# A change to a kernel

A Trainium2 kernel in Tile. Each change is traced through the code before it is run; then its result is given, and at the end why.

## The inputs

From the reference program:

~~~python
D_MODEL = 1024
BATCH = 1
SEQ = 256
DEPTH = 2
N_MIXERS = 2
N_A = (DEPTH + 1) // N_MIXERS
N_B = DEPTH // N_MIXERS
S5_WIDTH = D_MODEL
S5_GROUP = 16
S5_GROUPS = S5_WIDTH // S5_GROUP
S5_STATE = 64
S5_CHUNK = 128
S5_DT_MIN = 1e-3
S5_DT_MAX = 1e-1
N_HEADS = 8
HEAD_DIM = D_MODEL // N_HEADS
ATTN_WIDTH = N_HEADS * HEAD_DIM
MOBA_BLOCK = 256
MOBA_TOPK = 3
Q_BLOCK = 128
ROPE_THETA = 500000.0
ROT_DIM = HEAD_DIM // 4
D_FF = 2816
MACARON_WEIGHT = 0.5
EPS = 1e-6
kernel_name = 'hybrid_s5_moba_macaron'
_drawn_inputs = setup_inputs
def setup_inputs(seed: int = 0) -> dict:
    key = jax.random.key(seed)
    ks = jax.random.split(key, 24)
    f32 = jnp.float32
    nrm = lambda k, shape, scale: jax.random.normal(k, shape, f32) * scale
    x = nrm(ks[0], (BATCH, SEQ, D_MODEL), 1.0)
    ffn_norm = 1.0 + nrm(ks[1], (DEPTH, 2, D_MODEL), 0.02)
    ffn_w_gate = nrm(ks[2], (DEPTH, 2, D_MODEL, D_FF), D_MODEL ** -0.5)
    ffn_w_up = nrm(ks[3], (DEPTH, 2, D_MODEL, D_FF), D_MODEL ** -0.5)
    ffn_w_down = nrm(ks[4], (DEPTH, 2, D_FF, D_MODEL), D_FF ** -0.5)
    mix_norm = 1.0 + nrm(ks[5], (DEPTH, D_MODEL), 0.02)
    s5_w_in = nrm(ks[6], (N_A, D_MODEL, S5_WIDTH), D_MODEL ** -0.5)
    s5_a_re = -0.5 + nrm(ks[7], (N_A, S5_GROUPS, S5_STATE), 0.01)
    s5_a_im = math.pi * jnp.arange(S5_STATE, dtype=f32)[None, None, :] + nrm(ks[8], (N_A, S5_GROUPS, S5_STATE), 0.01)
    s5_log_dt = jax.random.uniform(ks[9], (N_A, S5_GROUPS), f32, math.log(S5_DT_MIN), math.log(S5_DT_MAX))
    s5_b_re = nrm(ks[10], (N_A, S5_GROUPS, S5_STATE, S5_GROUP), (2 * S5_GROUP) ** -0.5)
    s5_b_im = nrm(ks[11], (N_A, S5_GROUPS, S5_STATE, S5_GROUP), (2 * S5_GROUP) ** -0.5)
    s5_c_re = nrm(ks[12], (N_A, S5_GROUPS, S5_GROUP, S5_STATE), S5_STATE ** -0.5)
    s5_c_im = nrm(ks[13], (N_A, S5_GROUPS, S5_GROUP, S5_STATE), S5_STATE ** -0.5)
    s5_d = nrm(ks[14], (N_A, S5_WIDTH), 1.0)
    s5_w_glu = nrm(ks[15], (N_A, S5_WIDTH, S5_WIDTH), S5_WIDTH ** -0.5)
    s5_w_out = nrm(ks[16], (N_A, S5_WIDTH, D_MODEL), S5_WIDTH ** -0.5)
    moba_w_qkv = nrm(ks[17], (N_B, D_MODEL, 3 * ATTN_WIDTH), D_MODEL ** -0.5)
    moba_q_norm = 1.0 + nrm(ks[18], (N_B, HEAD_DIM), 0.02)
    moba_k_norm = 1.0 + nrm(ks[19], (N_B, HEAD_DIM), 0.02)
    moba_w_out = nrm(ks[20], (N_B, ATTN_WIDTH, D_MODEL), ATTN_WIDTH ** -0.5)
    return {'x': x, 'ffn_norm': ffn_norm, 'ffn_w_gate': ffn_w_gate, 'ffn_w_up': ffn_w_up,
            'ffn_w_down': ffn_w_down, 'mix_norm': mix_norm, 's5_w_in': s5_w_in,
            's5_a_re': s5_a_re, 's5_a_im': s5_a_im, 's5_log_dt': s5_log_dt,
            's5_b_re': s5_b_re, 's5_b_im': s5_b_im, 's5_c_re': s5_c_re, 's5_c_im': s5_c_im,
            's5_d': s5_d, 's5_w_glu': s5_w_glu, 's5_w_out': s5_w_out,
            'moba_w_qkv': moba_w_qkv, 'moba_q_norm': moba_q_norm, 'moba_k_norm': moba_k_norm,
            'moba_w_out': moba_w_out}
def setup_inputs(seed=0):
    import zlib
    import numpy as np
    out = dict(_drawn_inputs(seed))
    spreads = {}
    factors = {'ffn_norm': 3.451,
     'mix_norm': 5.563,
     's5_a_re': 8.0,
     's5_b_re': 2.82,
     's5_b_im': 2.855,
     's5_c_re': 2.825,
     's5_c_im': 2.855,
     'moba_q_norm': 8.0,
     'moba_k_norm': 8.0}
    for name, (base, spread) in spreads.items():
        noise = np.random.default_rng([zlib.crc32(name.encode()), seed]).standard_normal(out[name].shape)
        drawn = base * np.exp(spread * noise) if base else spread * noise
        out[name] = __import__('jax').numpy.asarray(drawn.astype(out[name].dtype))
    for name, factor in factors.items():
        out[name] = (out[name] * factor).astype(out[name].dtype)
    return out
~~~

## The kernel

This version passes the check below. Parts that the changes do not touch are left out, as marked.

~~~python
import math
from contextlib import ExitStack
import numpy as np
import concourse.bass as bass
import concourse.tile as tile
from concourse import mybir
from concourse._compat import with_exitstack
F32 = mybir.dt.float32
F32R = mybir.dt.float32r
AF = mybir.ActivationFunctionType
OP = mybir.AluOpType
AX = mybir.AxisListType
D = 1024
SEQ = 256
DFF = 2816
NJ = DFF // 256
HEADS = 8
EPS = 1e-6
RAW = 3
HB = 9
NEG = -3.0e38
TWO_PI = 2.0 * math.pi
MAGIC = 12582912.0
FIRST, STEP, OFF = 20, 10, (0, 5, 6, 7, 11, 0, 7, 9)
class Stream:
    def __init__(self, nc, units, raw_pool, hl_pool):
        self.nc, self.units, self.rp, self.hp = nc, units, raw_pool, hl_pool
        self.raw = {}
        self.freed = set()
        self.nd = 0
        self.halves = []
        self.first = {}
        for u in range(len(units)):
            self.first[u] = len(self.halves)
            self.halves += [(u, 0), (u, 1)]
        self.hl = {}
        self.slots = list(range(HB))
        self.ns = 0
        self.dmas()
    def dmas(self):
        while self.nd < len(self.units) and (self.nd < RAW or self.nd - RAW in self.freed):
            t = self.rp.tile([128, 2048], F32, name="raw", tag="raw", bufs=RAW)
            self.units[self.nd][1](t)
            self.raw[self.nd] = t
            self.nd += 1
    def free_raw(self, u):
        self.freed.add(u)
        self.dmas()
    def can(self):
        return self.ns < len(self.halves) and self.halves[self.ns][0] < self.nd and bool(self.slots)
    def split(self):
        nc = self.nc
        u, i = self.halves[self.ns]
        slot = self.slots.pop(0)
        r = self.raw[u][:, i * 1024:(i + 1) * 1024]
        hi = self.hp.tile([128, 1024], F32R, name="whi", tag=f"whi{slot}", bufs=1)
        lo = self.hp.tile([128, 1024], F32R, name="wlo", tag=f"wlo{slot}", bufs=1)
        gains = self.units[u][2]
        if gains is None:
            nc.scalar.activation(hi, r, AF.Copy)
            nc.vector.tensor_tensor(lo, r, hi.bitcast(F32), op=OP.subtract)
        else:
            for a in range(2):
                c = slice(a * 512, a * 512 + 512)
                g = self.gT[:, gains + 2 * i + a:gains + 2 * i + a + 1]
                nc.scalar.activation(hi[:, c], r[:, c], AF.Identity, scale=g)
                nc.vector.scalar_tensor_tensor(lo[:, c], r[:, c], g, hi[:, c].bitcast(F32),
                                               op0=OP.mult, op1=OP.subtract)
        self.hl[self.ns] = (hi, lo, slot)
        self.ns += 1
        if i == 1:
            self.free_raw(u)
    def pump(self, n=1):
        while n > 0 and self.can():
            self.split()
            n -= 1
    def get(self, u, i):
        s = self.first[u] + i
        while self.ns <= s:
            assert self.can(), (s, self.ns, self.nd)
            self.split()
        return self.hl[s][:2]
    def release(self, u, i):
        s = self.first[u] + i
        self.slots.append(self.hl.pop(s)[2])
@with_exitstack
def trunk_kernel(ctx: ExitStack, tc, x, ffn_norm, ffn_w_gate, ffn_w_up, ffn_w_down, mix_norm,
                 s5_w_in, s5_a_re, s5_a_im, s5_log_dt, s5_b_re, s5_b_im, s5_c_re, s5_c_im, s5_d,
                 s5_w_glu, s5_w_out, moba_w_qkv, moba_q_norm, moba_k_norm, moba_w_out,
                 consts, out, phases=("f00", "s5", "f01", "f10", "moba", "f11")):
    nc = tc.nc
    ctx.enter_context(tc.manual_schedule())
    cp = ctx.enter_context(tc.tile_pool(name="const", bufs=1))
    rp = ctx.enter_context(tc.tile_pool(name="raws", bufs=RAW))
    hp = ctx.enter_context(tc.tile_pool(name="hl", bufs=HB))
    xp = ctx.enter_context(tc.tile_pool(name="xt", bufs=1))
    sp = ctx.enter_context(tc.tile_pool(name="small", bufs=2))
    pp = ctx.enter_context(tc.tile_pool(name="ps", bufs=1, space=bass.MemoryType.PSUM))
    dp = ctx.enter_context(tc.tile_pool(name="scratch", bufs=1, space=bass.MemoryType.DRAM))
    def psM():
        return pp.tile([128, 512], F32, name="pM", tag="M", bufs=2)
    def psR():
        return pp.tile([128, 512], F32, name="pR", tag="R", bufs=2)
    def psA(i):
        return pp.tile([128, 512], F32, name=f"pA{i}", tag=f"A{i}", bufs=1)
    mm = nc.tensor.matmul
    NB = 8
    EW = 3 * 4 * 65
    dA = [dp.tile([128, 1024], F32, name=f"dA_{b}") for b in range(NB)]
    dE = [dp.tile([128, EW], F32, name=f"dE_{b}") for b in range(NB)]
    dB = [dp.tile([128, 1536], F32, name=f"dB_{b}") for b in range(NB)]
    units = []
    where = {}
    GAIN = {"f00": 0, "f01": 8, "f10": 16, "f11": 24, "s5": 32, "moba": 40}
    def add(key, load, gains=None):
        where[key] = len(units)
        units.append((key, load, gains))
    def ld_gu(l, i, j, a, step=4):
        def f(t):
            v = t.rearrange("p (k c) -> p k c", c=512)
            cs = slice(j * 256, (j + 1) * 256)
            for k in range(0, 4, step):
                r = slice(a * 512 + k * 128, a * 512 + (k + step) * 128)
                for o, w in ((0, ffn_w_gate), (256, ffn_w_up)):
                    nc.sync.dma_start(v[:, k:k + step, o:o + 256],
                                      w[l, i, r, cs].rearrange("(k p) c -> p k c", p=128))
        return f
    def ld_rows(w, r0):
        def f(t):
            nc.sync.dma_start(t.rearrange("p (k c) -> p k c", c=1024),
                              w[r0:r0 + 256, :].rearrange("(k p) c -> p k c", p=128))
        return f
    def ld_cols(w, r0, c0):
        def f(t):
            nc.sync.dma_start(t.rearrange("p (k c) -> p k c", c=512),
                              w[r0:r0 + 512, c0:c0 + 512].rearrange("(k p) c -> p k c", p=128))
        return f
    def ffn_units(tag, l, i):
        for j in range(NJ):
            add((tag, "g", j, 0), ld_gu(l, i, j, 0, 4 if units else 2), GAIN[tag])
            add((tag, "g", j, 1), ld_gu(l, i, j, 1), GAIN[tag] + 4)
            add((tag, "d", j), ld_rows(ffn_w_down[l, i], j * 256))
    def s5_units():
        for nh in range(2):
            for a in range(2):
                add(("win", nh, a), ld_cols(s5_w_in[0], a * 512, nh * 512), GAIN["s5"] + 4 * a)
        for b in range(4):
            add(("glu", b), ld_rows(s5_w_glu[0], b * 256))
        for b in range(4):
            add(("so", b), ld_rows(s5_w_out[0], b * 256))
    QKV = [("k", 0), ("q", 0), ("k", 1), ("q", 1), ("v", 0), ("v", 1)]
    QOFF = {"q": 0, "k": 1024, "v": 2048}
    def moba_units():
        for kind, hh in QKV:
            for a in range(2):
                add((kind, hh, a), ld_cols(moba_w_qkv[0], a * 512, QOFF[kind] + hh * 512), GAIN["moba"] + 4 * a)
        for b in range(4):
            add(("mo", b), ld_rows(moba_w_out[0], b * 256))
    for ph in phases:
        if ph[0] == "f":
            ffn_units(ph, int(ph[1]), int(ph[2]))
        elif ph == "s5":
            s5_units()
        else:
            moba_units()
    ones = cp.tile([128, 128], F32, name="ones")
    nc.gpsimd.memset(ones, 1.0)
    def warm(func):
        w = sp.tile([128, 1], F32, name="warm", tag="warm", bufs=1)
        nc.scalar.activation(w, ones[:, 0:1], func)
    warm(AF.Exp)
    cst = cp.tile([128, 320], F32, name="cst")
    ident = cst[:, 0:128]
    cmask = cst[:, 128:256]
    cosT = cst[:, 256:288].rearrange("p (t f) -> p t f", t=2)
    sinT = cst[:, 288:320].rearrange("p (t f) -> p t f", t=2)
    nc.scalar.dma_start(cst, consts)
    gn = cp.tile([48, 128], F32, name="gn")
    nc.scalar.dma_start(gn[0:32], ffn_norm.rearrange("l i (k p) -> (l i k) p", p=128))
    nc.scalar.dma_start(gn[32:48], mix_norm.rearrange("l (k p) -> (l k) p", p=128))
    h = [cp.tile([128, D], F32, name=f"h{t}") for t in range(2)]
    def ld_x(t):
        nc.sync.dma_start(h[t], bass.AP(tensor=x.tensor, offset=x.offset + t * 128 * D,
                                        ap=[[D, 4], [4 * D, 32], [1, D]]))
    ld_x(0)
    ld_x(1)
    if "s5" in phases:
        tstack = ExitStack()
        tabp = tstack.enter_context(tc.tile_pool(name="tab", bufs=1))
        scn = tabp.tile([32, 2, 128], F32, name="scn")
        ldt = tabp.tile([32, 2], F32, name="ldt")
        dnat = tabp.tile([32, 32], F32, name="dnat")
        nc.gpsimd.dma_start(ldt, s5_log_dt[0].rearrange("(q g) -> q g", g=2))
        nc.gpsimd.dma_start(scn[:, 0, :], s5_a_re[0].rearrange("(q g) p -> q (g p)", g=2))
        nc.gpsimd.dma_start(scn[:, 1, :], s5_a_im[0].rearrange("(q g) p -> q (g p)", g=2))
        nc.gpsimd.dma_start(dnat, s5_d[0].rearrange("(q c) -> q c", c=32))
    st = Stream(nc, units, rp, hp)
    gT = cp.tile([128, 48], F32, name="gT")
    st.gT = gT
    def gains():
        ps = psR()
        nc.tensor.transpose(ps[:, 0:48], gn, ident[0:48, 0:48])
        nc.vector.tensor_copy(gT, ps[:, 0:48])
    X = {}
    Rr = {}
    def rsq(o, v, n):
        e = sp.tile([128, n], F32, name="rs_e", tag=f"rs_e{n}", bufs=2)
        nc.gpsimd.tensor_tensor(o, v, nhalf[:, 0:n], op=OP.pow)
        nc.gpsimd.tensor_tensor(e, o, o, op=OP.mult)
        nc.gpsimd.tensor_tensor(e, e, v, op=OP.mult)
        nc.gpsimd.tensor_scalar(e, e, -0.5, 1.5, op0=OP.mult, op1=OP.add)
        nc.gpsimd.tensor_tensor(o, o, e, op=OP.mult)
    nhalf = cp.tile([128, 8], F32, name="nhalf")
    nc.gpsimd.memset(nhalf, -0.5)
    SS = {}
    def prep(t, n, ph, sq=True):
        if (ph, "x") not in X:
            X.clear()
            X[ph, "x"] = True
            X["h"] = xp.tile([128, 8, 256], F32R, name="xh")
            X["l"] = xp.tile([128, 8, 256], F32R, name="xl")
        hh = h[t][:, n * 512:(n + 1) * 512]
        ps = psR()
        pv = ps.rearrange("p (k c) -> p k c", c=128)
# ... lines 225 to 231 left out
    def squares(t, n):
        if n == 0:
            SS[t] = sp.tile([128, 2], F32, name="ss", tag="ss", bufs=4)
        hh = h[t][:, n * 512:(n + 1) * 512]
        sq = sp.tile([128, 512], mybir.dt.bfloat16, name="sq", tag="sq", bufs=1)
        nc.scalar.activation(sq, hh, AF.Square, accum_out=SS[t][:, n:n + 1])
        if n == 1:
            v = sp.tile([128, 1], F32, name="ms", tag="ms", bufs=4)
            nc.gpsimd.tensor_tensor(v, SS[t][:, 0:1], SS[t][:, 1:2], op=OP.add)
            nc.gpsimd.tensor_scalar(v, v, 1.0 / D, EPS, op0=OP.mult, op1=OP.add)
            r = sp.tile([128, 1], F32, name="rr", tag="rr", bufs=4)
            rsq(r, v, 1)
            Rr[t] = r
    def diag_of_r():
        for t in range(2):
            Rr["diag", t] = sp.tile([128, 128], F32, name="rdiag", tag="rdiag", bufs=2)
            nc.vector.tensor_scalar(Rr["diag", t], ident, Rr[t], None, op0=OP.mult)
    def rows_of_r():
        ps = psR()
        for t in range(2):
            mm(ps[:, t * 128:(t + 1) * 128], ones, Rr["diag", t], start=True, stop=True)
        Rr["row"] = sp.tile([128, 256], F32, name="rrow", tag="rrow", bufs=1)
        nc.vector.tensor_copy(Rr["row"], ps[:, 0:256])
    def finish(t, n, acc, scale):
        hh = h[t][:, n * 512:(n + 1) * 512]
        nc.vector.scalar_tensor_tensor(hh, acc, scale, hh, op0=OP.mult, op1=OP.add)
# ... lines 258 to 273 left out
    def entry_hooks(ph):
        return {2: [lambda: prep(1, 1, ph)]}
    def mm3(o, xh, xl, wh, wl, start, stop):
        mm(o, xh, wh, start=start, stop=False)
        mm(o, xh, wl, start=False, stop=False)
        mm(o, xl, wh, start=False, stop=stop)
# ... lines 280 to 293 left out
    def bank_mm(acc, t, n, lh, ll, u, kks, first, last):
        for kk in kks:
            wh, wl = st.get(u, kk)
            c = slice(n * 512, n * 512 + 512)
            mm3(acc[2 * t + n], lh[:, kk, t * 128:t * 128 + 128], ll[:, kk, t * 128:t * 128 + 128],
                wh[:, c], wl[:, c], first and kk == kks[0], last and kk == kks[-1])
    def store(t, n):
        hh = h[t][:, n * 512:(n + 1) * 512]
        nc.sync.dma_start(bass.AP(tensor=out.tensor, offset=out.offset + t * 128 * D + n * 512,
                                  ap=[[D, 4], [4 * D, 32], [1, 512]]), hh)
    def ffn(tag, nxt, entry, fill):
        V = nc.vector
        with tc.tile_pool(name="ffn_" + tag, bufs=2) as fp:
            acc = [None] * 4
            AT = {}
# ... lines 309 to 329 left out
            def act(j, f, ps):
                gr = fp.tile([128, 2, 256], F32, name="gr", bufs=2)
                V.tensor_tensor(gr, ps.rearrange("p (i c) -> p i c", i=2),
                                Rr["row"][:, None, :].to_broadcast([128, 2, 256]), op=OP.mult)
                sg = fp.tile([128, 256], F32, name="sg", bufs=1)
# ... lines 335 to 337 left out
                a = fp.tile([128, 256], F32, name="act", bufs=1)
                V.tensor_tensor(a, gr[:, 1, :], sg, op=OP.mult)
                if f == 0:
                    AT[j] = [fp.tile([128, 2, 256], F32R, name=n, bufs=2) for n in ("ah", "al")]
# ... lines 342 to 344 left out
            def dn(j, f):
                u = where[tag, "d", j]
                for t in range(2):
                    for n in range(2):
                        if j == 0 and f == 0:
                            acc[2 * t + n] = psA(2 * t + n)
                        bank_mm(acc, t, n, *AT[j], u, [f], j == 0 and f == 0, False)
                    if t == 1:
                        st.release(u, f)
                    st.pump()
            L = NJ - 1
            fills = {1: [fill], 2: [fill], 4: [fill], 6: [fill]}
            for j in range(NJ):
                if j == 0:
                    p0 = gu(0, 0, entry)
                    p1 = gu(0, 1, {2: [diag_of_r], 3: [lambda: warm(AF.Silu)], 4: [rows_of_r, lambda: act(0, 0, p0)]})
                    act(0, 1, p1)
                    continue
# ... lines 363 to 369 left out
            def part(j, f):
                return lambda t, n: bank_mm(acc, t, n, *AT[j], where[tag, "d", j], [f], False, (j, f) == (L, 1))
            boundary(nxt, [part(L - 1, 1), part(L, 0), part(L, 1)], acc, 0.5)
            st.release(where[tag, "d", L - 1], 1)
            for i in range(2):
                st.release(where[tag, "d", L], i)
    def tables(tp):
        V, P = nc.vector, nc.gpsimd
        def T(name, *shape):
            return tp.tile([128] + list(shape), F32, name=name)
        def tt(o, a, b, op, eng=V):
            eng.tensor_tensor(o, a, b, op=op)
        def ts(o, a, s1, s2, op0, op1, eng=V):
            if op1 is None:
                eng.tensor_scalar(o, a, s1, None, op0=op0)
            else:
                eng.tensor_scalar(o, a, s1, s2, op0=op0, op1=op1)
        MP = [[T(f"mp{i}{k}", 4, 4, 2, 16) for i in range(2)] for k in range(2)]
        CPD = [T(f"cpd{k}", 2, 4, 2, 16) for k in range(2)]
# ... lines 389 to 393 left out
        dts = tp.tile([32, 2], F32, name="dts")
        nc.scalar.activation(dts, ldt, AF.Exp)
        dtb = tp.tile([32, 2, 64], F32, name="dtb")
# ... lines 397 to 408 left out
        are, aim, mag, rho = T("are", 32), T("aim", 32), T("mag", 32), T("rho", 32)
        tt(are, ar, dt, OP.mult)
        nc.scalar.activation(mag, are, AF.Exp)
        nc.scalar.activation(rho, are, AF.Exp, scale=4.0)
        yield
        def pt(o, a, b, op):
            P.tensor_tensor(o, a, b, op=op)
        def pts(o, a, s1, op0, s2=None, op1=None):
            if op1 is None:
                P.tensor_scalar(o, a, s1, None, op0=op0)
            else:
                P.tensor_scalar(o, a, s1, s2, op0=op0, op1=op1)
        e16 = T("e16", 2, 32, 17)
        eu, ev = T("eu", 512), T("ev", 512)
        def e_step(e, nq, m):
            n = 2 * nq * m
            z0 = eu[:, 0:n].rearrange("p (i q c) -> p i q c", i=2, c=m)
            z1 = ev[:, 0:n].rearrange("p (i q c) -> p i q c", i=2, c=m)
            x, o = e[:, :, :, 1:m + 1], e[:, :, :, m + 1:2 * m + 1]
            kr = e[:, None, 0, :, m:m + 1].to_broadcast([128, 2, nq, m])
            ki = e[:, None, 1, :, m:m + 1].to_broadcast([128, 2, nq, m])
            tt(z0, x, kr, OP.mult)
            tt(z1, x, ki, OP.mult)
            tt(o[:, 0], z0[:, 0], z1[:, 1], OP.subtract)
            tt(o[:, 1], z0[:, 1], z1[:, 0], OP.add)
# ... lines 434 to 482 left out
        def dbl(s_o, c_o, s_i, c_i):
            pt(e0, s_i, c_i, OP.mult)
            pt(e1, s_i, s_i, OP.mult)
            pts(s_o, e0, 2.0, OP.mult)
            pts(c_o, e1, -2.0, OP.mult, 1.0, OP.add)
# ... lines 488 to 498 left out
        def cm(orr, oi, xr, xi, yr, yi):
            pt(e0, xr, yr, OP.mult)
            pt(e1, xi, yi, OP.mult)
            pt(orr, e0, e1, OP.subtract)
            pt(e0, xr, yi, OP.mult)
            pt(e1, xi, yr, OP.mult)
            pt(oi, e0, e1, OP.add)
# ... lines 506 to 546 left out
        W = [w[:, 0:256].rearrange("p (q s n) -> p q s n", s=4, n=16) for w in (w0, w1)]
# ... lines 548 to 550 left out
            def bc(a):
                return a[:, qs, None, :].to_broadcast([128, 4, 4, 16])
            def lb(a):
                return a[:, qs, :, None].to_broadcast([128, 4, 4, 16])
# ... lines 555 to 570 left out
        T1 = {}
        def t1_tab(b, i):
            mp = MP[b % 2]
            if i == 0:
                T1[b] = tp.tile([128, 2, 4, 128], F32, name="t1", bufs=1)
            ps = psR()
            for q4 in range(4):
                nc.tensor.transpose(ps[:, q4 * 128:(q4 + 1) * 128],
                                    mp[i][:, q4].rearrange("p s g n -> p (s g n)"), ident)
            nc.scalar.activation(T1[b][:, i].rearrange("p q c -> p (q c)"), ps, AF.Copy)
        def t1_store(b):
            nc.scalar.dma_start(dA[b], T1.pop(b).rearrange("p i q c -> p (i q c)"))
        def t3_tab(b):
            mp, cpd = MP[b % 2], CPD[b % 2]
            qs = slice(4 * b, 4 * b + 4)
            ps = psR()
            pk = ps[:, 0:128].rearrange("p (q c) -> p q c", c=32)
            for qq in range(4):
                for i in range(2):
                    mm(pk[:, qq, :], mp[i][:, qq].rearrange("p s g n -> p (s g n)"),
                       cpd[:, i, qq].rearrange("p g n -> p (g n)"), start=i == 0, stop=i == 1)
            dg = tp.tile([128, 4, 32], F32, name="dg")
            V.tensor_tensor(dg[96:128], ident[96:128, None, 96:128].to_broadcast([32, 4, 32]),
                            dTq[96:128, qs, None].to_broadcast([32, 4, 32]), op=OP.mult)
            V.tensor_tensor(dg[96:128], dg[96:128], pk[96:128], op=OP.add)
            for t in range(4):
                for s in range(t + 1):
                    o = t3[s * 32:(s + 1) * 32, :, t, :]
                    if s == t:
                        V.tensor_copy(o, dg[96:128])
                    else:
                        a = 3 - t + s
                        nc.scalar.activation(o, pk[a * 32:(a + 1) * 32], AF.Copy)
        def t3_store(b):
            nc.scalar.dma_start(dB[b][:, 1024:1536], t3.rearrange("p q t c -> p (q t c)"))
        ET = {}
        def e_tab(b, i):
            qs = slice(4 * b, 4 * b + 4)
            if i == 0:
                et = ET[b] = tp.tile([128, 3, 4, 65], F32, name="et", bufs=2)
                V.memset(et[:, 2, :, 0:1], 0.0)
                V.tensor_copy(et[:, 2, :, 1:65], rho[:, qs, None].to_broadcast([128, 4, 64]))
                V.tensor_copy(et[:, 0:2, :, 0:17], e16[:, :, qs, :])
            e_step(ET[b][:, 0:2], 4, 16 << i)
        def e_store(b):
            nc.scalar.dma_start(dE[b], ET.pop(b).rearrange("p i q c -> p (i q c)"))
        produce(0)
        produce(1)
        todo = {}
        for b in range(NB):
            for fn, off in zip((lambda b: t1_tab(b, 0), lambda b: t1_tab(b, 1), t1_store, t3_tab, t3_store,
                                lambda b: e_tab(b, 0), lambda b: e_tab(b, 1), e_store), OFF):
                todo.setdefault(FIRST + STEP * b + off, []).append(lambda fn=fn, b=b: fn(b))
            if b + 2 < NB:
                todo.setdefault(FIRST + STEP * b + OFF[3], []).append(lambda b=b: produce(b + 2))
        for k in range(max(todo) + 1):
            while slot[0] < k:
                yield
            for fn in todo.get(k, ()):
                fn()
    def s5(nxt, entry):
        V, P = nc.vector, nc.gpsimd
        with tc.tile_pool(name="s5", bufs=1) as wp:
            U = wp.tile([128, 32, 2, 32], F32, name="U")
            gf = wp.tile([128, 8, 256], F32, name="gf")
            S, H, TA, TE, TB = {}, {}, {}, {}, {}
            GT, GS = {}, {}
            acc = [None] * 4
            def ld_a(b):
                TA[b] = wp.tile([128, 1024], F32, name="TA", bufs=3)
                nc.sync.dma_start(TA[b], dA[b])
            def ld_e(b):
                TE[b] = wp.tile([128, 3, 4, 65], F32, name="TE", bufs=3)
                nc.sync.dma_start(TE[b].rearrange("p i q c -> p (i q c)"), dE[b])
            def ld_b(b):
                TB[b] = wp.tile([128, 1536], F32, name="TB", bufs=3)
                nc.sync.dma_start(TB[b], dB[b])
            def w_in(nh, t, hooks):
                uA, uB = where["win", nh, 0], where["win", nh, 1]
                ps = psM()
                product(ps, t, uA, uB, hooks)
                us = wp.tile([128, 512], F32, name="us", tag="us", bufs=3)
                nc.scalar.activation(us, ps, AF.Identity, scale=Rr[t])
                V.transpose(U[:, nh * 16:(nh + 1) * 16, t, :], us.rearrange("p (q c) -> p q c", c=32))
            def t1(b):
                tv = TA.pop(b).rearrange("p (i q c) -> p i q c", i=2, c=128)
                ps = psA(b) if b < 4 else psM()
                for i in range(2):
                    for q in range(4):
                        c = i * 256 + q * 64
                        mm(ps[:, c:c + 64], tv[:, i, q, :], U[:, 4 * b + q, :, :], start=True, stop=True)
                S[b] = ps
            def rot(b):
                sv = S.pop(b).rearrange("p (i q c) -> p i q c", i=2, c=64)
                e = TE.pop(b)
                ec, es, rh = (e[:, None, i] for i in range(3))
                wv = [wp.tile([128, 2, 4, 64], F32, name=f"wv{i}", tag="us", bufs=3) for i in range(2)]
                pv = [wp.tile([128, 2, 4, 64], F32, name=f"pv{i}", bufs=1) for i in range(2)]
                zi = wp.tile([128, 2, 4, 65], F32, name="zi", bufs=1)
                zo = wp.tile([128, 2, 4, 65], F32, name="zo", bufs=2)
                hr = wp.tile([128, 2, 4, 64], F32, name="hr", bufs=2)
                def bc(a, lo):
                    return a[:, :, :, lo:lo + 64].to_broadcast([128, 2, 4, 64])
                V.memset(zi[:, :, :, 0:1], 0.0)
                V.tensor_tensor(wv[0], sv, bc(ec, 1), op=OP.mult)
                V.tensor_tensor(wv[1], sv, bc(es, 1), op=OP.mult)
                V.tensor_tensor(zi[:, 0, :, 1:65], wv[0][:, 0], wv[1][:, 1], op=OP.add)
                V.tensor_tensor(zi[:, 1, :, 1:65], wv[0][:, 1], wv[1][:, 0], op=OP.subtract)
                for i in range(2):
                    V.tensor_tensor_scan(zo[:, i].rearrange("p q c -> p (q c)"),
                                         e[:, 2].rearrange("p q c -> p (q c)"),
                                         zi[:, i].rearrange("p q c -> p (q c)"), 0.0, op0=OP.mult, op1=OP.add)
                z = zo[:, :, :, 0:64]
                P.tensor_tensor(pv[0], z, bc(ec, 0), op=OP.mult)
                P.tensor_tensor(pv[1], z, bc(es, 0), op=OP.mult)
                P.tensor_tensor(hr[:, 0], pv[0][:, 0], pv[1][:, 1], op=OP.subtract)
                P.tensor_tensor(hr[:, 1], pv[0][:, 1], pv[1][:, 0], op=OP.add)
                H[b] = hr
            def t1rot(b):
                t1(b)
                if b + 3 < NB:
                    ld_a(b + 3)
                rot(b)
                if b + 3 < NB:
                    ld_e(b + 3)
                st.pump()
            def y_out(b):
                tb = TB.pop(b)
                v2 = tb[:, 0:1024].rearrange("p (i q c) -> p i q c", i=2, c=128)
                v3 = tb[:, 1024:1536].rearrange("p (q c) -> p q c", c=128)
                ps = psR()
                hr = H.pop(b)
                for q in range(4):
                    o = ps[:, q * 64:(q + 1) * 64]
                    mm(o, v3[:, q, :], U[:, 4 * b + q, :, :], start=True, stop=False)
                    mm(o, v2[:, 0, q, :], hr[:, 0, q, :], start=False, stop=False)
                    mm(o, v2[:, 1, q, :], hr[:, 1, q, :], start=False, stop=True)
                if b + 3 < NB:
                    ld_b(b + 3)
                yg = wp.tile([128, 4, 2, 32], F32, name="yg", bufs=1)
                nc.scalar.activation(yg.rearrange("p q t c -> p (q t c)"), ps[:, 0:256], AF.Gelu_apprx_tanh)
                gs = wp.tile([128, 2, 4, 32], F32, name="gs", bufs=1)
                for t in range(2):
                    V.transpose(gs[:, t], yg[:, :, t, :])
                GS[b] = gs
            def g_tr(b):
                ps = psR()
                gs = GS.pop(b)
                if b == 0:
                    GT["h"] = xp.tile([128, 8, 256], F32R, name="xh")
                    GT["l"] = xp.tile([128, 8, 256], F32R, name="xl")
                for t in range(2):
                    nc.tensor.transpose(ps[:, t * 128:(t + 1) * 128], gs[:, t].rearrange("p q c -> p (q c)"),
                                        ident)
                nc.scalar.activation(gf[:, b, :], ps[:, 0:256], AF.Copy)
                nc.scalar.activation(GT["h"][:, b, :], ps[:, 0:256], AF.Copy)
                V.tensor_tensor(GT["l"][:, b, :], ps[:, 0:256], GT["h"][:, b, :].bitcast(F32), op=OP.subtract)
            def glu(b, after=None):
                u = where["glu", b // 2]
                if b == 0:
                    for i in range(4):
                        acc[i] = psA(i)
                gh, gl = GT["h"][:, b, :], GT["l"][:, b, :]
                wh, wl = st.get(u, b % 2)
                for o in range(8):
                    d = acc[o // 2][:, (o % 2) * 256:(o % 2) * 256 + 256]
                    c = slice(o * 128, o * 128 + 128)
                    mm(d, wh[:, c], gh, start=b == 0 and o % 2 == 0, stop=False, skip_group_check=True)
                    mm(d, wh[:, c], gl, start=False, stop=False, skip_group_check=True)
                    mm(d, wl[:, c], gh, start=False, stop=b == NB - 1, skip_group_check=True)
                    if o == 7:
                        st.release(u, b % 2)
                    if o % 4 == 3:
                        st.pump()
                    if after is not None and o % 2 == 1:
                        after(o // 2)
            def gate(i):
                if i == 0:
                    warm(AF.Sigmoid)
                sg = wp.tile([128, 2, 256], F32, name="us", tag="us", bufs=3)
                nc.scalar.activation(sg, acc[i].rearrange("p (a c) -> p a c", a=2), AF.Sigmoid)
                g = gf[:, 2 * i:2 * i + 2, :]
                V.tensor_tensor(g, g, sg, op=OP.mult)
                gh, gl = (GT[p][:, 2 * i:2 * i + 2, :] for p in "hl")
                V.tensor_copy(gh, g)
                V.tensor_tensor(gl, g, gh.bitcast(F32), op=OP.subtract)
            def so(b, t, n, last=False):
                u = where["so", b]
                if b == 0:
                    acc[2 * t + n] = psA(2 * t + n)
                gh, gl = (GT[p][:, 2 * b:2 * b + 2, :] for p in "hl")
                bank_mm(acc, t, n, gh, gl, u, [0, 1], b == 0, last)
            ld_a(0)
            ld_e(0)
            ld_a(1)
            ld_e(1)
            w_in(0, 0, entry_hooks("s5") if entry else {})
            ld_a(2)
            ld_e(2)
            w_in(0, 1, {})
            for b in range(3):
                ld_b(b)
            w_in(1, 0, {4: [lambda: t1rot(0)], 6: [lambda: t1rot(1)]})
            w_in(1, 1, {2: [lambda: t1rot(2)], 5: [lambda: t1rot(3)]})
            y_out(0)
            y_out(1)
            t1rot(4)
            g_tr(0)
            y_out(2)
            t1rot(5)
            g_tr(1)
            for b in range(3, NB):
                glu(b - 3)
                y_out(b)
                if b + 3 < NB:
                    t1rot(b + 3)
                g_tr(b - 1)
            glu(5)
            g_tr(7)
            glu(6)
            glu(7, gate)
            for b in range(2):
                for t in range(2):
                    for n in range(2):
                        so(b, t, n)
                    if t == 1:
                        for i in range(2):
                            st.release(where["so", b], i)
                    st.pump()
                st.pump()
            boundary(nxt, [lambda t, n: so(2, t, n), lambda t, n: so(3, t, n, True)], acc, 1.0)
            for b in (2, 3):
                for i in range(2):
                    st.release(where["so", b], i)
    def moba(nxt):
        V, P = nc.vector, nc.gpsimd
        SCL = 128 ** -0.5
        with tc.tile_pool(name="moba", bufs=1) as wp:
            gq = wp.tile([128, 2, 128], F32, name="gq")
            for i, g in enumerate((moba_q_norm, moba_k_norm)):
                nc.sync.dma_start(gq[:, i, :], bass.AP(tensor=g.tensor, offset=g.offset,
                                                       ap=[[0, 128], [1, 128]]))
            vs = [wp.tile([128, D], F32, name=f"vs{t}") for t in range(2)]
            oh = wp.tile([128, 8, 256], F32R, name="oh")
            ol = wp.tile([128, 8, 256], F32R, name="ol")
            qkT, QS, QN, SC, PR, PT = {}, {}, {}, {}, {}, {}
            def chunk(kind, hh, t, hooks):
                uA, uB = where[kind, hh, 0], where[kind, hh, 1]
                ps = psM()
                product(ps, t, uA, uB, hooks)
                if kind == "v":
                    nc.scalar.activation(vs[t][:, hh * 512:(hh + 1) * 512], ps, AF.Identity, scale=Rr[t])
                    return
                qs = wp.tile([128, 512], F32, name="qs", bufs=2)
                nc.scalar.activation(qs, ps, AF.Identity, scale=Rr[t])
                ss = wp.tile([128, 4], F32, name="qss", bufs=2)
                sq = wp.tile([128, 128], F32, name="qsq", bufs=1)
                for i in range(4):
                    nc.scalar.activation(sq, qs[:, i * 128:(i + 1) * 128], AF.Square, accum_out=ss[:, i:i + 1])
                P.tensor_scalar(ss, ss, 1.0 / 128, EPS, op0=OP.mult, op1=OP.add)
                rs = wp.tile([128, 4], F32, name="qrs", bufs=2)
                rsq(rs, ss, 4)
                QS[kind, hh, t] = (qs, rs)
            def rope(kind, hh, t):
                qs, rs = QS.pop((kind, hh, t))
                qn = wp.tile([128, 4, 128], F32, name="qn", bufs=2)
                g = gq[:, 0 if kind == "q" else 1, :]
                for i in range(4):
                    V.scalar_tensor_tensor(qn[:, i, :], qs[:, i * 128:(i + 1) * 128], rs[:, i:i + 1], g,
                                           op0=OP.mult, op1=OP.mult)
                x1, x2 = qn[:, :, 0:16], qn[:, :, 16:32]
                cb = cosT[:, t, None, :].to_broadcast([128, 4, 16])
                sb = sinT[:, t, None, :].to_broadcast([128, 4, 16])
                m = [wp.tile([128, 4, 16], F32, name=f"rp{i}", bufs=1) for i in range(4)]
                V.tensor_tensor(m[0], x1, cb, op=OP.mult)
                V.tensor_tensor(m[1], x2, sb, op=OP.mult)
                V.tensor_tensor(m[2], x2, cb, op=OP.mult)
                V.tensor_tensor(m[3], x1, sb, op=OP.mult)
                V.tensor_tensor(x1, m[0], m[1], op=OP.subtract)
                V.tensor_tensor(x2, m[2], m[3], op=OP.add)
                QN[kind, hh, t] = qn
            def qk_tr(kind, hh, t):
                if t == 0:
                    qkT[kind, hh] = wp.tile([128, 4, 256], F32, name=kind + "T", bufs=2)
                qn = QN.pop((kind, hh, t))
                ps = psR()
                pv = ps.rearrange("p (i c) -> p i c", c=128)
                for i in range(4):
                    nc.tensor.transpose(pv[:, i, :], qn[:, i, :], ident)
                nc.scalar.activation(qkT[kind, hh][:, :, t * 128:(t + 1) * 128], pv, AF.Copy)
            def scores(hd):
                hh, i = divmod(hd, 4)
                q, k = qkT["q", hh], qkT["k", hh]
                ps = psA(i)
                mm(ps[:, 0:128], q[:, i, 0:128], k[:, i, 0:128], start=True, stop=True)
                mm(ps[:, 128:384], q[:, i, 128:256], k[:, i, 0:256], start=True, stop=True)
                dv = ps.rearrange("p (a c) -> p a c", c=256)[:, :, 0:128]
                V.tensor_tensor(dv, dv, cmask[:, None, :].to_broadcast([128, 2, 128]), op=OP.add)
                mx = wp.tile([128, 2], F32, name="mx", bufs=3)
                V.reduce_max(mx[:, 0:1], ps[:, 0:128], axis=AX.X)
                V.reduce_max(mx[:, 1:2], ps[:, 128:384], axis=AX.X)
                V.tensor_scalar(mx, mx, -SCL, None, op0=OP.mult)
                SC[hd] = (ps, mx)
            def expo(hd):
                ps, mx = SC.pop(hd)
                pr = wp.tile([128, 384], F32, name="pr", bufs=4)
                sm = wp.tile([128, 2], F32, name="sm", bufs=4)
                nc.scalar.activation(pr[:, 0:128], ps[:, 0:128], AF.Exp, bias=mx[:, 0:1], scale=SCL,
                                     accum_out=sm[:, 0:1])
                nc.scalar.activation(pr[:, 128:384], ps[:, 128:384], AF.Exp, bias=mx[:, 1:2], scale=SCL,
                                     accum_out=sm[:, 1:2])
                PR[hd] = (pr, sm)
            def normal(hd):
                pr, sm = PR[hd]
                V.reciprocal(sm, sm)
                V.tensor_scalar(pr[:, 0:128], pr[:, 0:128], sm[:, 0:1], None, op0=OP.mult)
                V.tensor_scalar(pr[:, 128:384], pr[:, 128:384], sm[:, 1:2], None, op0=OP.mult)
            def p_tr(hd):
                pr, _ = PR.pop(hd)
                ps = psR()
                for i in range(3):
                    nc.tensor.transpose(ps[:, i * 128:(i + 1) * 128], pr[:, i * 128:(i + 1) * 128], ident)
                PT[hd] = wp.tile([128, 384], F32, name="pT", bufs=7)
                nc.scalar.activation(PT[hd], ps[:, 0:384], AF.Copy)
            def p_v(hd):
                p = PT.pop(hd)
                ps = psR()
                c = slice(hd * 128, hd * 128 + 128)
                mm(ps[:, 0:256], vs[0][:, c], p[:, 0:256], start=True, stop=False)
                mm(ps[:, 128:256], vs[1][:, c], p[:, 256:384], start=False, stop=True)
                nc.scalar.activation(oh[:, hd, :], ps[:, 0:256], AF.Copy)
                V.tensor_tensor(ol[:, hd, :], ps[:, 0:256], oh[:, hd, :].bitcast(F32), op=OP.subtract)
            plan = {}
            def at(slot, fn, *a):
                plan.setdefault(divmod(slot, 4), []).append(lambda: fn(*a))
            prods = [(kind, hh, t) for kind, hh in QKV for t in range(2)]
            for i in range(8):
                at(4 * (i + 1) + 2, rope, *prods[i])
                at(4 * (i + 2) + 1, qk_tr, *prods[i])
            for hd in range(8):
                g = 24 + 4 * hd if hd < 4 else 30 + 2 * hd
                for i, fn in ((0, scores), (1, expo), (3, normal), (5, p_tr)):
                    at(g + i, fn, hd)
            for hd in range(4):
                at((42, 44, 46, 47)[hd], p_v, hd)
            for i, (kind, hh, t) in enumerate(prods):
                hooks = {2 * s + 1: plan.get((i, s), []) for s in range(4)}
                if i == 0:
                    hooks.update(entry_hooks("moba"))
                chunk(kind, hh, t, hooks)
            acc = [None] * 4
            def mo(b, t, n, last=False):
                u = where["mo", b]
                if b == 0:
                    acc[2 * t + n] = psA(2 * t + n)
                bank_mm(acc, t, n, oh[:, 2 * b:2 * b + 2, :], ol[:, 2 * b:2 * b + 2, :], u, [0, 1], b == 0, last)
            for b in range(2):
                for t in range(2):
                    for n in range(2):
                        mo(b, t, n)
                    if t == 1:
                        for i in range(2):
                            st.release(where["mo", b], i)
                    for fn in plan.get((12, 2 * b + t), []):
                        fn()
                    for hd in ((), (4,), (5, 6), (7,))[2 * b + t]:
                        p_v(hd)
                    st.pump(2)
            boundary(nxt, [lambda t, n: mo(2, t, n), lambda t, n: mo(3, t, n, True)], acc, 1.0)
            for b in (2, 3):
                for i in range(2):
                    st.release(where["mo", b], i)
    tab = tables(tabp) if "s5" in phases else iter(())
    next(tab, None)
    slot = [0]
    def fill():
        slot[0] += 1
        next(tab, None)
    starts = [(0, 0), (1, 0), (0, 1), (1, 1)]
    squares(0, 0)
    squares(0, 1)
    for t, n in starts:
        prep(t, n, phases[0], False)
        if (t, n) == (0, 0):
            gains()
        else:
            st.pump()
    first = {2: [lambda: [squares(1, n) for n in range(2)]],
             4: [lambda: next(tab, None)], 6: [lambda: next(tab, None)]}
    for i, ph in enumerate(phases):
        nxt = phases[i + 1] if i + 1 < len(phases) else None
        if ph[0] == "f":
            ffn(ph, nxt, entry_hooks(ph) if i else first, fill)
        else:
            if ph == "s5":
                for _ in tab:
                    slot[0] += 1
                tstack.close()
                s5(nxt, i > 0)
            else:
                moba(nxt)
def host_consts():
    c = np.zeros((128, 320), np.float32)
    c[:, 0:128] = np.eye(128, dtype=np.float32)
    r = np.arange(128)
    pos = 4 * (r % 32) + r // 32
    c[:, 128:256] = np.where(pos[None, :] <= pos[:, None], 0.0, NEG).astype(np.float32)
    inv = (500000.0 ** (-np.arange(0, 32, 2, dtype=np.float64) / 32)).astype(np.float32)
    for t in range(2):
        ang = (pos + 128 * t).astype(np.float32)[:, None] * inv[None, :]
        c[:, 256 + 16 * t:272 + 16 * t] = np.cos(ang)
        c[:, 288 + 16 * t:304 + 16 * t] = np.sin(ang)
    return c
_INS = ['x', 'ffn_norm', 'ffn_w_gate', 'ffn_w_up', 'ffn_w_down', 'mix_norm', 's5_w_in', 's5_a_re',
        's5_a_im', 's5_log_dt', 's5_b_re', 's5_b_im', 's5_c_re', 's5_c_im', 's5_d', 's5_w_glu',
        's5_w_out', 'moba_w_qkv', 'moba_q_norm', 'moba_k_norm', 'moba_w_out']
_OUTS = [((1, 256, 1024), 'float32')]
def kernel(**inputs):
# ... lines 989 to 994 left out
    for name in _INS + ["consts"]:
        a = np.ascontiguousarray(inputs[name])
        arrays[f"in_{name}_dram"] = a
        args.append(nc.dram_tensor(f"in_{name}_dram", a.shape, mybir.dt.from_np(a.dtype), kind="ExternalInput").ap())
    for i, (shape, dtype) in enumerate(_OUTS):
        dt = mybir.dt.from_np(np.dtype(dtype))
        args.append(nc.dram_tensor(f"out_{i}_dram", shape, dt, kind="ExternalOutput").ap())
# ... lines 1002 to 1007 left out
~~~

## The check

Each version is built for the chip and then run in the instruction-level simulator with its race detector on. The run must end, and the outputs must be finite and agree with the reference within bounds. A version can fail by a data race, a semaphore race, a deadlock, NaN or inf, wrong values, a read of memory that it has not written, or a refusal by the build. The simulator fills memory that was never written with NaN and refuses most reads of bytes that still belong to an earlier tile. Tile gives a tile its slot at its first write; tiles of one tag take their slots in the order in which the code first writes them, while other ready work may be reordered; a deadlock over slots is found when the kernel is built. The race detector takes semaphore waits and drains, with what follows from them, as order. Queue order serves between TensorE's matmuls and transposes, except in the row-tile case below; on another engine it does not order a compute instruction's write after an earlier compute instruction's read, whatever the distance. It also counts as data races, when nothing orders them, two engines on one PSUM bank and 32-partition quadrant, reads included; two matmuls from different row tiles of one tiling mode into one bank and quadrant; and two Pool instructions in which different Q7 cores both read or both write the same 16 partitions, the cores being counted from each operand's start partition. A wait on an engine's compute instruction covers its earlier compute instructions. Most reads of SBUF or PSUM bytes last written under another tensor's name are refused, padding included.

## Change 1, to the kernel above

~~~diff
--- before.py
+++ after.py
@@ -21,7 +21,7 @@
 NEG = -3.0e38
 TWO_PI = 2.0 * math.pi
 MAGIC = 12582912.0
-FIRST, STEP, OFF = 20, 10, (0, 5, 6, 7, 11, 0, 7, 9)
+FIRST, STEP, OFF = 20, 10, (0, 5, 6, 7, 9, 0, 7, 9)
 class Stream:
     def __init__(self, nc, units, raw_pool, hl_pool):
         self.nc, self.units, self.rp, self.hp = nc, units, raw_pool, hl_pool
@@ -768,10 +768,8 @@
             ld_a(2)
             ld_e(2)
             w_in(0, 1, {})
-            for b in range(3):
-                ld_b(b)
             w_in(1, 0, {4: [lambda: t1rot(0)], 6: [lambda: t1rot(1)]})
-            w_in(1, 1, {2: [lambda: t1rot(2)], 5: [lambda: t1rot(3)]})
+            w_in(1, 1, {2: [lambda: ld_b(0), lambda: t1rot(2)], 5: [lambda: ld_b(1), lambda: t1rot(3), lambda: ld_b(2)]})
             y_out(0)
             y_out(1)
             t1rot(4)
~~~

### Trace

1. The hunks, in order.
 - Hunk 1 changes `OFF[4]` from 11 to 9. That entry is zipped with `t3_store`, so it touches the table tile `t3`, `dB[b][:, 1024:1536]` and the position of one `nc.scalar.dma_start` among the fill slots.
 - Hunk 2 removes the loop `ld_b(b)` for b in 0..2 that stood before `w_in(1, 0, ...)`.
 - Hunk 2 also puts `ld_b(0)` into hook 2 of `w_in(1, 1, ...)` ahead of `t1rot(2)`, and `ld_b(1)` and `ld_b(2)` into hook 5 around `t1rot(3)`. It touches tag `TB` (bufs=3), the SP queue and `dB[0..2]`.

2. Slots for hunk 1 follow `FIRST + STEP * b + off`.
 - b=0: `t3_tab` 27, `t3_store` 29 (was 31), `e_tab` 20 and 27, `e_store` 29.
 - b=3: `t3_tab` 57, store 59.
 - b=7: `t3_tab` 97, store 99 (was 101).
 - `max(todo)` falls from 101 to 99, because `e_store(7)` is also at 99.
 Is any store skipped? `for k in range(max(todo) + 1)` reaches 99, and `for _ in tab: slot[0] += 1` drains the generator before `s5`. All eight stores are emitted.

3. Is `t3` complete at +9? `t3_tab(b)` writes every block s ≤ t within a single call, with no `yield` inside: the s == t block through `V.tensor_copy`, the others through `nc.scalar.activation`. Nothing in `todo` for offsets 8 to 11 writes `t3`: offset 10 is the next block's `t1_tab(b+1, 0)` and `e_tab(b+1, 0)`, offset 11 has nothing else. The blocks s > t are filled by lines not printed. Any such setup sits ahead of the `todo` loop, since the generator runs straight down, so it precedes slot 29 too. The contents stored are the same.

4. Does the next writer of `t3` come after the store? `t3_tab(b+1)` is at +17, the store at +9: a gap of eight slots, formerly six. The WAR edge on one tile is tracked either way. `produce(b + 2)` is appended at offset 7, after `t3_tab(b)` in that slot; its body is left out. It already ran between `t3_tab` and the old store, and the new store still follows it, so the bytes it could alter are the same.

5. Order inside slot 29: the `zip` appends `t3_store` before `e_store`. One reads `t3` and writes `dB`, the other reads `ET` and writes `dE`. They share no memory. The earlier ACT-queue DMA waits for the Vector copies of `t3_tab`, traced before it. Vector's work up to there depends on nothing traced after the store, so the wait cannot form a cycle.

6. Hunk 2, who writes `TB[b]` before its reader? `y_out(b)` does `TB.pop(b)`. `y_out(0)` follows the whole `w_in(1, 1, ...)` call. Hook 2 fires `ld_b(0)`; hook 5 fires `ld_b(1)`, `t1rot(3)`, `ld_b(2)`. Do hooks 2 and 5 fire with lists of several callables? `product` is left out, but keys 2 and 5 carried `t1rot(2)` and `t1rot(3)` already, and `4: [rows_of_r, lambda: act(0, 0, p0)]` is a two-entry list of the same kind. No KeyError arises. The lambdas hold constants, so there is no late-binding slip.

7. Rotation of `TB`: first writes come in the order 0, 1, 2, then `ld_b(3)` in `y_out(0)`, after the matmuls that read `TB[0]`. b=3 takes slot 0 once those finish; `y_out(4)` calls `ld_b(7)`, which takes the slot of b=4. The sequence of tiles is the old one. No slot waits on a later reader.

8. Could the SP queue lock? New order: `ld_a(3)`, `ld_e(3)`, `ld_a(4)`, `ld_e(4)`, `ld_b(0)`, `ld_a(5)`, `ld_e(5)`, `ld_b(1)`, `ld_a(6)`, `ld_e(6)`, `ld_b(2)`, with raw loads in between. `ld_e(6)` waits on the reads of `TE[3]` in `rot(3)`, traced before it, and `ld_b(2)` behind it is needed only by `y_out(2)`. `rot(3)` needs `TA[3]`, `TE[3]` and `U`, none of them from `TB`. Every wait points backwards.

9. DRAM dependency: `dB[0..2]` are written before `s5` starts, and read by SP later. The Trainium skill's DMA page says queue sharing orders nothing and the completion semaphore is what counts. The `dB_b` are pool tiles, so that wait is generated wherever the read is placed.

10. Memory under `TB`: the pool "s5" reserves the same three buffers, and `tstack.close()` still precedes it. Each load covers all 1536 columns, so no byte of an older tile is exposed. No PSUM bank changes its owner, and `st.pump()` calls keep their order.

11. Weighing: no fault was found. The riskiest new access is the late `ld_b(2)`, closed by `y_out(2)` standing after `w_in(1, 1, ...)`. For `t3_store`, the closing fact is that `t3_tab` finishes at +7. The forecast is that the version passes.

Verdict before the run: it passes the check (chance of passing: 95 in 100).

### Result

The version passed the check.

## Why change 1 passed

A near version deadlocked:

~~~text
DeadlockException: Deadlock detected!
Tile hr_3309 (needed by I-3319, InstTensorTensor from kernel.py::686) is waiting for a slot of tag 'hr' (without tag= or offset=, a tile's tag is its name) of pool 's5' (bufs=2); all of that tag's slots are held by hr_3205, hr_3252.
Tile TE_3365 (needed by I-3366, InstDMACopy from kernel.py::644) is waiting for a slot of tag 'TE' (without tag= or offset=, a tile's tag is its name) of pool 's5' (bufs=3); all of that tag's slots are held by TE_3217, TE_3264, TE_3321.
If the tiles on a line above must be live at the same time, raise bufs= for their tag or give some of them another tag.
  line 1000, in kernel: with tile.TileContext(nc) as tc:
~~~

From that version to this one:

~~~diff
--- before.py
+++ after.py
@@ -22,5 +22,5 @@
 TWO_PI = 2.0 * math.pi
 MAGIC = 12582912.0
-FIRST, STEP, OFF = 20, 10, (0, 5, 6, 7, 11, 0, 7, 9)
+FIRST, STEP, OFF = 20, 10, (0, 5, 6, 7, 9, 0, 7, 9)
 class Stream:
     def __init__(self, nc, units, raw_pool, hl_pool):
@@ -770,5 +770,5 @@
             w_in(0, 1, {})
             w_in(1, 0, {4: [lambda: t1rot(0)], 6: [lambda: t1rot(1)]})
-            w_in(1, 1, {2: [lambda: t1rot(2)], 5: [lambda: t1rot(3), lambda: ld_b(0), lambda: ld_b(1), lambda: ld_b(2)]})
+            w_in(1, 1, {2: [lambda: ld_b(0), lambda: t1rot(2)], 5: [lambda: ld_b(1), lambda: t1rot(3), lambda: ld_b(2)]})
             y_out(0)
             y_out(1)
~~~

The riskiest point is the position of the first `TB` loads among the DMAs on the SP queue.

Tag `hr` has two buffers, so the third `hr`, in `rot(2)`, needs `H[0]` released. Only `y_out(0)` does that, and it reads `TB[0]`. It stands after `w_in(1, 1, ...)`, so this slot waits on a reader later in the code.

In the near version all three `ld_b` followed `t1rot(3)`, behind its `ld_e(b + 3)`, which is `ld_e(6)`. By the order of ids, the held `hr_3205` and `hr_3252` are likely b=0 and 1, and `hr_3309` b=2. `TE_3365` is likely b=6, with b=3, 4 and 5 holding the slots. `ld_e(6)` needs `rot(3)` to read `TE[3]`. Those Pool reads come behind the stuck `hr` of `rot(2)`, and the load that would free it is queued behind `ld_e(6)`.

Here `ld_b(0)` precedes `t1rot(2)`, so it is ahead of `ld_e(6)` and the cycle is open. `ld_e(5)` needs only the Vector and Pool reads of `TE[2]`, which come before `hr` in `rot(2)`. `ld_b(1)` also precedes `ld_e(6)`. `ld_b(2)` may follow, since `ld_e(6)` does not need `y_out(2)`. The earlier kernel was protected by `for b in range(3): ld_b(b)` before the hooks. The rule comes from the code's buffer counts and the message.

On a chip. No chip run of this version is shown, and a pass in the simulator leaves that open.

The trace in hindsight. The forecast was right, but step 8, which had to decide it, closed the queue risk by wrong reasons. "none of them from `TB`" holds for the three tiles it lists, but the list is incomplete: the Pool part of `rot(3)` also runs behind the write of the third `hr`, which waits for `y_out(0)` and so for `TB[0]`. "Every wait points backwards" is false: that `hr` slot waits on a reader placed later. Its SP order is right, and the order holds because `ld_b(0)` is ahead of `ld_e(6)`. Step 11 names `ld_b(2)` as the riskiest, while the near version's cycle, read from the message's `hr` and `TE` lines and the code, runs through `TB[0]`. The slot numbers of steps 2 and 4 recount correctly. Steps 3 and 4 lean partly on left-out lines for the setup of `t3` and for `produce`; the pass settles that doubt for the simulator.

To carry over. When a load is moved later on a DMA queue, follow every slot wait of the DMAs now ahead of it, through the in-order compute engines and small tags such as `hr`. Check that none needs a reader of the moved load.
